# A change to a kernel

A Trainium2 kernel in Tile. Each change is traced through the code before it is run; then its result is given, and at the end why.

## The inputs

From the reference program:

~~~python
D_MODEL = 1024
BATCH = 1
SEQ = 256
DEPTH = 2
GRID_W = 64
CTX_LEN = 256
HEAD_DIM = 128
FNET_GROUPS = 4
FNET_GROUP_DIM = 64
FNET_WIDTH = FNET_GROUPS * FNET_GROUP_DIM
GQA_Q_HEADS = 6
GQA_KV_HEADS = 2
GQA_GROUP = GQA_Q_HEADS // GQA_KV_HEADS
AB_IN_WIDTH = FNET_WIDTH + (GQA_Q_HEADS + 2 * GQA_KV_HEADS) * HEAD_DIM
AB_OUT_WIDTH = FNET_WIDTH + GQA_Q_HEADS * HEAD_DIM
ROPE_THETA = 10000.0
Q_BLOCK = 128
NA_HEADS = 8
NA_WIDTH = NA_HEADS * HEAD_DIM
NA_KH = 8
NA_KW = 16
NA_ROWS_PER_BLOCK = Q_BLOCK // GRID_W
NEG_INF = -1e30
N_EXPERTS = 64
TOP_K = 8
EXPERT_DIM = 256
SHARED_DIM = 256
ROUTE_SCALE = 2.5
MOE_BLOCK = 128
DN_ALPHA = (2 * DEPTH) ** 0.25
DN_BETA = (8 * DEPTH) ** -0.25
N_EVEN = (DEPTH + 1) // 2
N_ODD = DEPTH // 2
LN_EPS = 1e-6
RMS_EPS = 1e-6
kernel_name = "hybrid_fourier_gqa_natten_moe_deepnorm"
_drawn_inputs = setup_inputs
def setup_inputs(seed: int = 0) -> dict:
    key = jax.random.key(seed)
    ks = iter(jax.random.split(key, 32))
    D = D_MODEL
    def nrm(shape, scale):
        return jax.random.normal(next(ks), shape, jnp.float32) * scale
    return {
        "x": nrm((BATCH, SEQ, D), 1.0),
        "c": nrm((BATCH, D), 1.0),
        "ctx": nrm((BATCH, CTX_LEN, D), 1.0),
        "c_ctx": nrm((D,), 1.0),
        "w_mod": nrm((DEPTH, D, 6 * D), 0.5 * D ** -0.5),
        "b_mod": nrm((DEPTH, 6 * D), 0.02),
        "ln1_g": 1.0 + nrm((DEPTH, D), 0.05),
        "ln1_b": nrm((DEPTH, D), 0.02),
        "ln2_g": 1.0 + nrm((DEPTH, D), 0.05),
        "ln2_b": nrm((DEPTH, D), 0.02),
        "ab_w_in": nrm((N_EVEN, D, AB_IN_WIDTH), D ** -0.5),
        "ab_w_fnet": nrm((N_EVEN, FNET_GROUPS, FNET_GROUP_DIM, FNET_GROUP_DIM), FNET_GROUP_DIM ** -0.5),
        "ab_q_norm": 1.0 + nrm((N_EVEN, HEAD_DIM), 0.05),
        "ab_k_norm": 1.0 + nrm((N_EVEN, HEAD_DIM), 0.05),
        "ab_w_out": nrm((N_EVEN, AB_OUT_WIDTH, D), AB_OUT_WIDTH ** -0.5 * DN_BETA),
        "na_w_in": nrm((N_ODD, D, 3 * NA_WIDTH), D ** -0.5),
        "na_rpb": nrm((N_ODD, NA_HEADS, 2 * NA_KH - 1, 2 * NA_KW - 1), 0.5),
        "na_w_out": nrm((N_ODD, NA_WIDTH, D), NA_WIDTH ** -0.5 * DN_BETA),
        "moe_w_router": nrm((DEPTH, D, N_EXPERTS), D ** -0.5),
        "moe_bias": nrm((DEPTH, N_EXPERTS), 0.01),
        "moe_w_gate": nrm((DEPTH, N_EXPERTS, D, EXPERT_DIM), D ** -0.5),
        "moe_w_up": nrm((DEPTH, N_EXPERTS, D, EXPERT_DIM), D ** -0.5),
        "moe_w_down": nrm((DEPTH, N_EXPERTS, EXPERT_DIM, D), EXPERT_DIM ** -0.5 * DN_BETA),
        "sh_w_gate": nrm((DEPTH, D, SHARED_DIM), D ** -0.5),
        "sh_w_up": nrm((DEPTH, D, SHARED_DIM), D ** -0.5),
        "sh_w_down": nrm((DEPTH, SHARED_DIM, D), SHARED_DIM ** -0.5 * DN_BETA),
    }
def setup_inputs(seed=0):
    import zlib
    import numpy as np
    out = dict(_drawn_inputs(seed))
    spreads = {}
    factors = {'ctx': 3.64, 'ab_q_norm': 8.0, 'ab_k_norm': 8.0, 'na_rpb': 8.0}
    for name, (base, spread) in spreads.items():
        noise = np.random.default_rng([zlib.crc32(name.encode()), seed]).standard_normal(out[name].shape)
        drawn = base * np.exp(spread * noise) if base else spread * noise
        out[name] = __import__('jax').numpy.asarray(drawn.astype(out[name].dtype))
    for name, factor in factors.items():
        out[name] = (out[name] * factor).astype(out[name].dtype)
    return out
~~~

## The kernel

This version passes the check below. Parts that the changes do not touch are left out, as marked.

~~~python
import math
from contextlib import ExitStack, nullcontext
from itertools import chain
import numpy as np
import concourse.bass as bass
import concourse.tile as tile
from concourse import mybir
from concourse.bass import ds
from concourse._compat import with_exitstack
F32 = mybir.dt.float32
F32R = mybir.dt.float32r
BF = mybir.dt.bfloat16
I32 = mybir.dt.int32
AF = mybir.ActivationFunctionType
OP = mybir.AluOpType
AX = mybir.AxisListType
PSUM = bass.MemoryType.PSUM
DRAM = bass.MemoryType.DRAM
D = 1024
NTOK = 256
HD = 128
NE = 64
NJ = 8
FF = 256
ALPHA = 4.0 ** 0.25
EPS = 1e-6
SCALE = HD ** -0.5
RSCALE = 2.5
FAR = 512.0
MAXB = 96
NK4 = 13
GRP = 2
SG = 8
class Plan:
    def __init__(self, layer):
        self.rank, self.cap, self.jobs = [], [], []
        if layer == 0:
# ... lines 38 to 49 stand in the diff
                    self.jobs.append([(a, 0, 1, 128), (b, 1, 3, 0)])
                elif kind == "s":
                    self.single(self.col(by[4].pop(0), 4))
                elif kind == "t":
                    a, b, c = self.col(by[3].pop(0), 3), self.col(by[3].pop(0), 3), self.col(by[2].pop(0), 2)
                    self.jobs.append([(a, 0, 3, 0), (b, 3, 1, 0)])
                    self.jobs.append([(b, 0, 2, 32), (c, 2, 2, 0)])
                elif by[1]:
                    self.pack((by[3].pop(0), 3), (by[1].pop(), 1))
                else:
                    self.pair(by[2].pop(0), by[2].pop(0))
        else:
            self.ahead = 4
            self.pair(0, 1)
            self.pair(2, 3)
            two, one = list(range(9, 41)), list(range(41, 64))
            big, three = [4, 5], [6, 7, 8]
            for kind in "ptptspt3ptpt3ptptspt3ptptp":
                if kind == "s":
                    self.single(self.col(big.pop(0), 4))
                elif kind == "3":
                    self.pack((three.pop(), 3), (one.pop(), 1))
                elif kind == "t":
                    self.pack((two.pop(0), 2), (one.pop(), 1), (one.pop(), 1))
                else:
                    self.pair(two.pop(0), two.pop(0))
        assert sorted(self.rank) == list(range(NE))
    def col(self, rank, lanes):
        self.rank.append(rank)
        self.cap.append(32 * lanes)
        return len(self.rank) - 1
    def single(self, c):
        self.jobs.append([(c, 0, 4, 0)])
    def pack(self, *rs):
        lane, job = 0, []
        for r, m in rs:
            job.append((self.col(r, m), lane, m, 0))
            lane += m
        self.jobs.append(job)
    def pair(self, r0, r1):
        self.pack((r0, 2), (r1, 2))
PLANS = [Plan(0), Plan(1)]
NJOB = [len(p.jobs) for p in PLANS]
@with_exitstack
def tile_block(ctx: ExitStack, tc: tile.TileContext, I, out):
    nc = tc.nc
    V, A, G, T, S = nc.vector, nc.scalar, nc.gpsimd, nc.tensor, nc.sync
    const = ctx.enter_context(tc.tile_pool(name="const", bufs=1))
    wp = ctx.enter_context(tc.tile_pool(name="wp", bufs=1))
    keep = ctx.enter_context(tc.tile_pool(name="keep", bufs=1))
    pp = ctx.enter_context(tc.tile_pool(name="pp", bufs=8, space=PSUM))
    dp = ctx.enter_context(tc.tile_pool(name="dp", bufs=1, space=DRAM))
    def bank(dt=F32):
        return pp.tile([128, 512], dt, name="bank", tag="bank")
    def w8(shape, name="w8", dt=F32):
        return wp.tile(shape, dt, name=name, tag="w8", bufs=11)
    def halves(name="half", dt=F32):
        return [w8([128, 4, 512], name, dt) for _ in range(2)]
    def row(w, j):
        return w[j // 4][:, j % 4]
    def two(w, j):
        return w[j // 4][:, j % 4:j % 4 + 2]
    def k4(shape, name="k4", dt=F32):
        return keep.tile(shape, dt, name=name, tag="k4", bufs=NK4)
    def k2(shape, name="k2", dt=F32):
        return keep.tile(shape, dt, name=name, tag="k2", bufs=5)
    def t8(shape, name="t8", dt=F32R):
        return keep.tile(shape, dt, name=name, tag="t8", bufs=4)
    def rows(ap_1d, n, name="row"):
        r = k4([128, D], name)
        G.dma_start(r[:n], bass.AP(tensor=ap_1d.tensor, offset=ap_1d.offset, ap=[[0, n], [1, D]]))
        return r
    def split(o_h, o_l, src, eng=V):
        return A.copy(o_h, src), eng.tensor_sub(o_l, src, o_h.bitcast(F32))
    def mm3(p, xh, xl, wh, wl, first, last):
        T.matmul(p, xh, wh, start=first, stop=False)
        T.matmul(p, xl, wh, start=False, stop=False)
        T.matmul(p, xh, wl, start=False, stop=last)
    class Stream:
        def __init__(self, ahead):
# ... lines 130 to 297 left out
    def spread(col):
        r = k4([128, D], "spread")
        for n in range(2):
            p = bank()
            for k in range(4):
                T.transpose(p[:, k * 128:k * 128 + 128], col[:, 4 * n + k:4 * n + k + 1].to_broadcast([128, 128]), ident)
            A.copy(r[:, n * 512:n * 512 + 512], p)
        return r
    def make_hT(l):
# ... lines 307 to 312 left out
        def scale(j):
            p = ps.pop(j)
# ... lines 315 to 395 left out
        if (id(w), jj) not in ready_parts:
            ready_parts[id(w), jj] = w_parts([128, 2, 512], two(w, jj), eng)
    def project(w, out_mm, tick, n=4, eng=V, nxt=None, within=None):
        ps = [bank() for _ in range(n)]
        for jj in range(0, NJ, 2):
            prefetch(w, jj, eng)
            wh, wl = ready_parts.pop((id(w), jj))
# ... lines 403 to 434 left out
    def mixer_ab(mp, st):
# ... lines 436 to 447 left out
        def mod_quarter(k):
            p = bank()
            for h_, w in enumerate(wm.pop(k)):
# ... lines 451 to 579 left out
        def attention(extra):
            sms, late = {}, None
            for i in range(len(units) + 3):
# ... lines 583 to 590 left out
                if 2 <= i < len(units) + 2:
                    late = attend(*units[i - 2], sms.pop(i - 2))
# ... lines 593 to 663 left out
        def out_split(k):
            w_out_split(wo, k // 4, k % 4, wl_.pop(k))
# ... lines 666 to 689 left out
    def mods_na():
        m = na.pop("mod")
# ... lines 692 to 694 left out
    def mixer_na(mp):
        load = na.pop("load")
# ... lines 697 to 747 left out
        def attention(units):
            sms, late = {}, None
            for i in range(len(units) + 3):
# ... lines 751 to 756 left out
                if 2 <= i < len(units) + 2:
                    late = attend(*units[i - 2], sms.pop(i - 2))
# ... lines 759 to 808 left out
        def out_of(t, mp, mid):
# ... lines 810 to 828 left out
            return pos_.pop(t)
# ... lines 830 to 864 left out
    def moe(l, out_of, nt, mp, pre=lambda: None, post=lambda: None):
        n2 = nt * 128
        pl = PLANS[l]
        NS = pl.ahead
# ... lines 869 to 892 left out
        def experts(cs):
# ... lines 894 to 900 left out
            for c, e in zip(new, es):
                have[c][1] = early.pop(c, None) or expert_dn(c, e)
# ... lines 903 to 919 left out
        def route(t, hp):
# ... lines 921 to 938 left out
            ss = mp.tile([128, 2], F32, name="ss", tag="ss", bufs=2)
            V.scalar_tensor_tensor(sg, sg, 1.0, M[:, t], op0=OP.mult, op1=OP.mult, accum_out=ss[:, 0:1])
            V.reciprocal(ss[:, 1:2], ss[:, 0:1])
            V.tensor_scalar(sg, sg, ss[:, 1:2], RSCALE, op0=OP.mult, op1=OP.mult)
            V.tensor_copy(ws0[:, t], sg[:, :NS])
            sgs[t] = sg
            yield
        def route_T(t):
            p = bank()
            T.transpose(p[:NE, :128], sgs.pop(t), ident)
            A.copy(wT[:, t], p[:NE, :128])
        sgs = {}
        rk = mp.tile([64, 8], F32, name="rk")
        ordi = mp.tile([1, 64], I32, name="ordi")
        wt = mp.tile([128, nt, NE + 2, 5], BF, name="wt")
        pos = mp.tile([128, nt, NE], F32, name="pos")
        ws0 = mp.tile([128, nt, NS], F32, name="ws0")
        G.memset(wt, 0.0)
        for t in range(nt):
            V.tensor_copy(wt[:, t, :NE, 3], pid.to_broadcast([128, NE]))
            G.memset(wt[:, t, :NE, 4], t * 128.0 - FAR)
        def running(dst, m, lo=0, hi=NE):
            p = bank()
            for t in range(nt):
                o = p[:, t * NE + lo:t * NE + hi]
                for u in range(t):
                    T.matmul(o, onesb, m[:, u, lo:hi], start=u == 0, stop=False)
                T.matmul(o, ub, m[:, t, lo:hi], start=t == 0, stop=True)
            V.scalar_tensor_tensor(dst[:, :, lo:hi], p[:, :nt * NE].rearrange("p (t e) -> p t e", t=nt)[:, :, lo:hi],
                                   1.0, m[:, :, lo:hi], op0=OP.add, op1=OP.mult)
        def weight_parts(w, lo, hi):
            for k in range(3):
                V.tensor_copy(wt[:, :, lo:hi, k], w)
                if k < 2:
                    V.tensor_sub(w, w, wt[:, :, lo:hi, k])
        def ranks():
            running(pos, M, 0, NS)
            p = bank()
            for t in range(nt):
                T.matmul(p[:NE, 0:1], M[:, t], onesb[:, 0:1], start=t == 0, stop=t == nt - 1)
            V.scalar_tensor_tensor(rk[:, 0:1], p[:NE, 0:1], rkc[l][:, 0:1], rkc[l][:, 1:2], op0=OP.mult, op1=OP.add)
            route_T(nt - 1)
            weight_parts(ws0, 0, NS)
            yield
            p = bank()
            T.transpose(p[:NE, :NE], rk[:, 0:1].to_broadcast([64, 64]), ident[:64, :64])
            perm = mp.tile([64, 64], F32, name="perm")
            V.tensor_scalar(perm, p[:NE, :NE], rk[:, 0:1], None, op0=OP.is_gt)
            V.reduce_sum(rk[:, 1:2], perm, axis=AX.X)
            V.tensor_scalar(perm, cst[:64, 0], rk[:, 1:2], None, op0=OP.is_equal)
            yield
            p = bank()
            T.matmul(p[0:1, 0:64], pid[:64], perm, start=True, stop=True)
            T.matmul(p[:64, 64:65], perm, pid[:64], start=True, stop=True)
            V.tensor_copy(ordi, p[0:1, 0:64])
            V.tensor_copy(rk[:, 2:3], p[:64, 64:65])
            wr = k2([128, nt, NE], "wr")
            p = bank()
            for t in range(nt):
                T.matmul(p[:, t * NE:t * NE + NE], wT[:, t], perm, start=True, stop=True)
            V.tensor_copy(wr, p[:, :nt * NE].rearrange("p (t e) -> p t e", t=nt))
            V.tensor_scalar(M, wr, 0.0, None, op0=OP.is_gt)
            yield
            running(pos, M, NS, NE)
            weight_parts(wr[:, :, NS:], NS, NE)
            yield
        jobs = pl.jobs
        njob = len(jobs)
        wsl = mp.tile([128, njob], F32, name="wsl")
        tok = mp.tile([128, njob], F32, name="tok")
        idx = mp.tile([128, njob], I32, name="idx")
        sent = range(3, njob - 4, 2) if l == 0 else ()
        idx2 = mp.tile([96, njob], I32, name="idx2")
        def token_index(i_, t_, e_):
            V.tensor_scalar(e_, t_, 0.0, pid[:t_.shape[0]], op0=OP.is_equal, op1=OP.mult)
            V.scalar_tensor_tensor(i_, t_, FAR, e_, op0=OP.add, op1=OP.add)
        def slot_info(sl, w_, t_, i_):
            V.reduce_sum(w_, sl[:, :, 0:3], axis=AX.X)
            V.tensor_add(t_, sl[:, :, 3], sl[:, :, 4])
            if l:
# ... lines 1019 to 1025 stand in the diff
                yield from slots(j0, j1)
                ready[0] = j1
                yield
        def slots(j0, j1):
            n = j1 - j0
            p = bank()
            ohs = {}
            def marks(j):
                ohs[j] = []
                for t in range(nt):
                    oh = mp.tile([128, 128], BF, name="oh", tag="oh", bufs=2 * nt)
                    for c, lane, m, off in jobs[j]:
                        V.tensor_scalar(oh[:, 32 * lane:32 * (lane + m)], ib[:, off:off + 32 * m], pos[:, t, c:c + 1],
                                        None, op0=OP.is_equal)
                    ohs[j].append(oh)
            def second(j):
                c, lane, m, off = jobs[j][1]
                for t, oh in enumerate(ohs[j]):
                    T.matmul(p[:32 * m, 256 + 2 * (j - j0):258 + 2 * (j - j0)], oh[:, 32 * lane:32 * (lane + m)],
                             wt[:, t, c, 3:5], start=t == 0, stop=t == nt - 1)
            def second_index(j):
                m = jobs[j][1][2]
                tk = mp.tile([96, 2], F32, name="tk2", tag="tk2", bufs=2)[:32 * m]
                V.tensor_copy(tk, p[:32 * m, 256 + 2 * (j - j0):258 + 2 * (j - j0)])
                V.tensor_add(tk[:, 0:1], tk[:, 0:1], tk[:, 1:2])
                token_index(idx2[:32 * m, j:j + 1], tk[:, 0:1], tk[:, 1:2])
            marks(j0)
            for j in range(j0, j1):
                if j + 1 < j1:
                    marks(j + 1)
                yield
                c0 = min(sg_[0] for sg_ in jobs[j])
                if j in sent and len(jobs[j]) > 1:
                    second(j)
                for t, oh in enumerate(ohs.pop(j)):
                    T.matmul(p[:, (j - j0) * 15:(j - j0) * 15 + 15], oh, wt[:, t, c0:c0 + 3, :],
                             start=t == 0, stop=t == nt - 1)
            sm = mp.tile([128, SG, 5, 3], F32, name="sm", tag="sm", bufs=1)
            sl = mp.tile([128, SG, 5], F32, name="sl", tag="sl", bufs=1)
            V.tensor_mul(sm[:, :n], p[:, :n * 15].rearrange("p (j c k) -> p j k c", c=3, k=5),
                         jm[:, j0:j1, None, :].to_broadcast([128, n, 5, 3]))
            V.reduce_sum(sl[:, :n], sm[:, :n], axis=AX.X)
            slot_info(sl[:, :n], wsl[:, j0:j1], tok[:, j0:j1], idx[:, j0:j1])
            for j in range(j0, j1):
                if j in sent and len(jobs[j]) > 1:
                    second_index(j)
        def act(p, w):
            a = mp.tile([128, FF], F32, name="a", tag="k1", bufs=4)
            s = mp.tile([128, FF], F32, name="s", tag="k1", bufs=4)
            order["act"] = A.activation(s, p[:, :FF], AF.Silu)
            V.scalar_tensor_tensor(a, s, w, p[:, FF:], op0=OP.mult, op1=OP.mult)
            return a
        def act_sigmoid(p):
            a = mp.tile([128, FF], F32, name="a", tag="k1", bufs=4)
            s = mp.tile([128, FF], F32, name="s", tag="k1", bufs=4)
            A.activation(s, p[:, :FF], AF.Sigmoid)
            V.tensor_mul(s, s, p[:, :FF])
            V.tensor_mul(a, s, p[:, FF:])
            return a
        def act_T(a, passes):
            pt = bank()
            for j in range(2):
                T.transpose(pt[:, j * 128:j * 128 + 128], a.rearrange("s (p j) -> s j p", j=2)[:, j], ident)
            src = pt[:, :256].rearrange("p (j s) -> p j s", j=2)
            if passes == 4:
                aT = mp.tile([128, 2, 128], F32, name="aT", tag="k1", bufs=4)
                A.copy(aT, src)
                return aT
            hl = [mp.tile([128, 2, 128], F32R, name="aT" + n, tag="k1", bufs=4) for n in "hl"]
            split(hl[0], hl[1], src)
            return hl
        def act_mul(p, w, passes):
            return act_T(act(p, w), passes)
        def segments(segs):
            if len(segs) == 1:
                return [(0, slice(0, 128), {})]
            out = []
            for k, (c, lane, m, off) in enumerate(segs):
                w = 2 if all(sg_[1] % 2 == 0 and sg_[2] % 2 == 0 for sg_ in segs) else 1
                for i in range(lane, lane + m, w):
# ... lines 1106 to 1173 left out
        if l == 0:
            xgs = [k4([128, D], f"xg{i}") for i in range(2)]
            for x in xgs:
# ... lines 1177 to 1180 left out
        after = []
# ... lines 1182 to 1204 left out
        def gather(x, idx_col):
            G.indirect_dma_start(out=x, out_offset=None, in_=h2d[:n2, :],
                                 in_offset=bass.IndirectOffsetOnAxis(ap=idx_col, axis=0),
                                 bounds_check=n2 - 1, oob_is_err=False)
# ... lines 1209 to 1225 left out
        def gather_mm(j0):
            two = range(j0, min(j0 + 2, njob))
            oh = k2([128, nt, 2, 128], "ohr", F32R)
            for t in range(nt):
                for j in two:
                    for c, lane, m, off in jobs[j]:
# ... lines 1232 to 1262 left out
        def send(j, ps):
# ... lines 1264 to 1266 left out
            for k, (c, lane, m, off) in enumerate(jobs[j]):
                i_ = (idx2 if k else idx)[:32 * m, j:j + 1]
# ... lines 1269 to 1327 left out
        def last_job(j, sc, g2, add_x):
            segs = jobs[j]
# ... lines 1330 to 1339 left out
            xT = xs.pop(j)
# ... lines 1341 to 1354 left out
        def overflow_blocks():
            n_blk = nc.values_load(nbk[0:1, 0:1], min_val=0, max_val=MAXB)
            with tc.For_i(0, n_blk) as i:
# ... lines 1358 to 1380 left out
                gather(x1, i1)
# ... lines 1382 to 1390 left out
        for sg_ in jobs:
# ... lines 1392 to 1395 left out
        with tc.manual_schedule(engines={mybir.EngineType.SP, mybir.EngineType.PE}):
# ... lines 1397 to 1404 left out
            def route_step(t):
                if t not in routes:
                    routes[t] = route(t, hps.pop(t))
# ... lines 1408 to 1411 left out
            for t in range(nt):
# ... lines 1413 to 1415 left out
                if t == nt - 1:
                    for c in range(1, NS) if l else range(1):
# ... lines 1418 to 1423 left out
            if l == 0:
                for c in range(1, NS):
# ... lines 1426 to 1433 left out
            def slots_until(j):
                while ready[0] < min(j, njob):
                    next(more)
            xs = {}
            if l == 0:
# ... lines 1439 to 1446 left out
                sh_step(0)
                route_step(3)
                sh_step(1, 2, 2)
                route_T(2)
                next(rank)
                sh_step(1, 2)
                slots_until(n0)
                affine()
                for j in range(2):
                    gather(xgs[j], idx[:, j:j + 1])
                next(rank)
                sh_step(3, 3)
                next(rank)
                sh_step(2)
                tr = slots_T(xgs[0], passes[0])
                xs[0] = next(tr)
                for _ in tr:
                    pass
                next(rank)
                sh_step(3)
            else:
                sh_step(0, 0)
                route_step(1)
                sh_step(0)
                route_step(1)
                route_T(0)
                sh_step(0)
                next(rank)
                sh_step(1)
                slots_until(n0)
                gm = gather_mm(0)
                affine()
                both(xs, 0, next(gm))
                next(gm)
                next(rank)
                for _ in gm:
                    pass
                next(rank)
                for c in range(NS, NS + 2):
                    early[c] = expert_dn(c, ds(S.value_load(ordi[0:1, c:c + 1], min_val=0, max_val=NE - 1), 1))
            for j in range(njob - l):
                segs = jobs[j]
                n_grp = 1 if sent and 2 < j < njob - 4 else GRP
                n_piece = -(-2 * nt // GRP)
                experts([sg_[0] for sg_ in segs])
                if j == njob - 1:
                    g2s = [modrow(l, "g2", s) for s in range(nt // 2)]
                    for t in range(nt):
                        xt[t] = k4([128, D], f"xr{t}")
                        S.dma_start(xt[t], xd[t * 128:t * 128 + 128, :])
                ws = [have[sg_[0]] for sg_ in segs]
                if l and j % 2 == 0 and 0 < j < njob - 2:
                    gm = gather_mm(j + 2)
                    both(xs, j + 2, next(gm))
                xT = xs.pop(j)
                if l and j == njob - 2:
                    next(gm, None)
                    g2s = [spread(raw[l][:, 5, 0])]
                if j == njob - 1:
                    for _ in sc:
                        pass
                    pre()
                p = pre_p.pop(j, None) or (gate_up3(xT, ws[0]) if passes[j] == 3 else gate_up(xT, ws, segs))
                if l and j == 0:
                    pre_p[1] = gate_up(xs[1], [have[sg_[0]] for sg_ in jobs[1]], jobs[1])
                a = act(p, wsl[:, j:j + 1])
                if j == njob - 1:
                    root_table()
                    add[0] = fold(g2s)
                if l:
                    if j == 0:
                        next(rank)
                        sh_step(1)
                        slots_until(3)
                        gm = gather_mm(2)
                        both(xs, 2, next(gm))
                        for _ in gm:
                            pass
                        experts((NS, NS + 1))
                        pre_p[2] = gate_up(xs[2], [have[sg_[0]] for sg_ in jobs[2]], jobs[2])
                        sh_step(1, 1)
                    next(gm, None)
                else:
                    if j + 2 < njob:
                        gather(xgs[j % 2], idx[:, j + 2:j + 3])
                    if j + 1 < njob:
                        tr = slots_T(xgs[(j + 1) % 2], passes[j + 1])
                        xs[j + 1] = next(tr)
                        next(tr)
                for _ in range(n_piece // 2):
                    next(sc, None)
                aT = act_T(a, passes[j])
                if l == 0:
                    next(tr, None)
                if l == 0 and j == 0:
                    sh_step(3)
                for _ in range(n_piece - n_piece // 2):
                    next(sc, None)
                ps = down3(aT, ws[0]) if passes[j] == 3 else down(aT, ws, segs)
                if j == 0:
                    for _ in rank:
                        pass
                next(more, None)
                next(more, None)
                slots_until(j + 1 + LA)
                if j >= n0 + 2:
                    next(over, None)
                if l and j == njob - 2:
                    for _ in sc:
                        pass
                    add_x = add[0] = fold(g2s)
                if j in sent:
                    send(j, ps)
                else:
                    grp.append(place(ps, tok[:, j:j + 1]))
                if sent and 0 <= j - (njob - 5) < nt:
                    fetch(j - (njob - 5))
                if len(grp) >= n_grp or j >= njob - 2:
                    for _ in sc:
                        pass
                    sc, grp = scatter(grp), []
            if l:
                last_job(njob - 1, sc, g2s[0], add_x)
                stats()
            else:
                for k, _ in enumerate(sc):
                    if k == 3:
                        stats()
            if l:
                after.extend(spread(lnc[:, k]) for k in range(2))
            post()
        overflow_blocks()
        return x_stats, after
    g2c = []
    def fold_ctx():
        for t in (2, 3):
            V.tensor_mul(acc[t], acc[t], g2c[0])
            V.tensor_add(xt[t], xt[t], acc[t])
        g2c.clear()
    def normalize(st, xs):
        for t, x in enumerate(xs):
            mu, rs = st[t]
            V.tensor_scalar(x, x, mu, rs, op0=OP.subtract, op1=OP.mult)
    def ln2_affine0():
        lg, lb = rows(I["ln2_g"][0], 128), rows(I["ln2_b"][0], 128)
        yield
        for t in range(2):
            V.tensor_mul(xt[t], xt[t], lg)
            yield
            V.tensor_add(xt[t], xt[t], lb)
            yield
    def finish1(st, lg, lb):
        def part(t, r):
            mu, rs = st[t]
            x = xt[t][:, r]
            V.scalar_tensor_tensor(x, x, mu, lg[:, r], op0=OP.subtract, op1=OP.mult)
            return V.scalar_tensor_tensor(x, x, rs, lb[:, r], op0=OP.mult, op1=OP.add)
        nm = const.tile([128, 1], F32, name="nm1")
        mu, rs = st[1]
        x = xt[1][:, 512:]
        V.tensor_scalar(nm, mu, rs, -1.0, op0=OP.mult, op1=OP.mult)
        A.activation(x, x, AF.Identity, bias=nm, scale=rs)
        G.tensor_mul(x, x, lg[:, 512:])
        G.tensor_add(x, x, lb[:, 512:])
        with tc.issue_after(part(0, slice(0, D)).ins):
            S.dma_start(out[0, 0:128, :], xt[0])
            part(1, slice(0, 512))
        S.dma_start(out[0, 128:256, :], xt[1])
    st = Stream(3)
    xt = []
    mix0 = ExitStack()
    mp = mix0.enter_context(tc.tile_pool(name="mix0", bufs=1))
    with tc.manual_schedule(engines={mybir.EngineType.SP, mybir.EngineType.PE}):
        yT, wo = mixer_ab(mp, st)
        st.drain()
        mod_flush()
    def out0(t, mp, mid):
        ps = [bank(), bank()]
        sl = slice(t * 128, t * 128 + 128)
        for j in range(NJ):
            if j == 6:
                mid()
            for n in range(2):
                mm3(ps[n], yT(0, j, sl), yT(1, j, sl), row(wo[n][0], j), row(wo[n][1], j), j == 0, j == NJ - 1)
        return ps
    mix0.close()
    with tc.tile_pool(name="moe0", bufs=1) as mp:
        normalize(moe(0, out0, 4, mp, preload_na, mods_na)[0], xt[:2])
# ... lines 1635 to 1640 left out
def _shape_constants():
    c = {}
    for l, pl in enumerate(PLANS):
# ... lines 1644 to 1647 left out
        m = np.zeros((128, len(pl.jobs), 3), np.float32)
        for j, segs in enumerate(pl.jobs):
            c0 = min(s[0] for s in segs)
            for col, lane, n, _ in segs:
                m[32 * lane:32 * (lane + n), j, col - c0] = 1.0
# ... lines 1653 to 1694 left out
def kernel(**inputs):
# ... lines 1696 to 1703 left out
    for n, a in host.items():
        arrays[f"in_{n}_dram"] = a
        I[n] = nc.dram_tensor(f"in_{n}_dram", a.shape, mybir.dt.from_np(a.dtype), kind="ExternalInput").ap()
    out = nc.dram_tensor("out_0_dram", (1, NTOK, D), F32, kind="ExternalOutput").ap()
# ... lines 1708 to 1711 left out
~~~

## The check

Each version is built for the chip and then run in the instruction-level simulator with its race detector on. The run must end, and the outputs must be finite and agree with the reference within bounds. A version can fail by a data race, a semaphore race, a deadlock, NaN or inf, wrong values, a read of memory that it has not written, or a refusal by the build. The simulator fills memory that was never written with NaN and refuses most reads of bytes that still belong to an earlier tile. Tile gives a tile its slot at its first write; tiles of one tag take their slots in the order in which the code first writes them, while other ready work may be reordered; a deadlock over slots is found when the kernel is built.

## Change 1, to the kernel above

~~~diff
--- before.py
+++ after.py
@@ -38,12 +38,14 @@
             self.ahead = 3
             by = {}
             d = self.ahead
-            for lanes, n in ((5, 2), (4, 6), (3, 22), (2, 29), (1, 2)):
+            for lanes, n in ((5, 2), (4, 6), (3, 22), (2, 28), (1, 3)):
                 by[lanes] = list(range(d, d + n))
                 d += n
             for e in range(self.ahead):
-                self.single(self.col(e, 4))
-            for kind in "ptsptpstp5ptsptpstp5ptsptpstp":
+                self.col(e, 3)
+            a = self.col(by[3].pop(0), 3)
+            self.jobs += [[(0, 0, 3, 0), (1, 3, 1, 0)], [(1, 0, 2, 32), (2, 2, 2, 0)], [(2, 0, 1, 64), (a, 1, 3, 0)]]
+            for kind in "ptsptpstp5ptsptpstp5ptsptpspp":
                 if kind == "5":
                     a, b = self.col(by[5].pop(0), 5), self.col(by[3].pop(0), 3)
                     self.single(a)
@@ -1019,7 +1021,7 @@
                 V.tensor_scalar(i_, t_, FAR, None, op0=OP.add)
             else:
                 token_index(i_, t_, sl[:, :, 0])
-        n0 = max(j for j in range(njob) if jobs[j][0][0] < NS) + 1
+        n0 = min(j for j in range(njob) if jobs[j][-1][0] >= NS)
         group = [0, n0, n0 + 4] + list(range(n0 + 4 + SG, njob, SG)) + [njob]
         def all_slots():
             for j0, j1 in zip(group, group[1:]):
~~~

### Trace

1. Hunk by hunk.
   - Plan(0): lane counts become (2, 28) and (1, 3). Columns 0..2 get 3 lanes each (cap 96). A new column `a` is packed into three hand-written two-segment jobs, and the kind string changes its tail.
   - `n0`: now the first job whose last column is at or beyond NS. It feeds `group`, the pre-loop `slots_until(n0)` and `if j >= n0 + 2`. The tiles reached include `idx`, `wsl`, `tok`, `wt`, `pos` and the PSUM bank in `slots`.

2. Does the layer 0 plan consume every rank? Ranks: 5-lane 3..4, 4-lane 5..10, 3-lane 11..32, 2-lane 33..60, 1-lane 61..63.
   - The string holds 13 p, 8 t, 6 s and two 5.
   - Threes: 1 for `a`, 16 for t, 2 for 5 and 3 for p with a one, giving 22.
   - Ones: 3. Twos: 8 for t plus 10 p at 2, giving 28. Fours: 6.
   - `assert sorted(self.rank) == list(range(NE))` holds. Jobs number 3+13+16+6+4 = 42.

3. Do the hand-written jobs cover their columns?
   - `a` is column 3.
   - Column 0: job 0 lanes 0..2, offset 0.
   - Column 1: job 0 lane 3 at offset 0, then job 1 lanes 0..1 at offset 32, which is 96 slots.
   - Column 2: job 1 lanes 2..3 at offset 0, then job 2 lane 0 at offset 64, also 96.
   - Column 3: job 2 lanes 1..3.
   - Each job spans at most two adjacent columns, so `wt[:, t, c0:c0 + 3, :]` holds them.

4. What is `n0`?
   - Layer 0, NS = 3: last columns of jobs 0, 1, 2 are 1, 2, 3, so `n0` = 2, where the old three singles gave 3.
   - Layer 1, NS = 4: jobs 0 and 1 end at columns 1 and 3 and job 2 begins beyond, so `n0` stays 2.
   - Layer 0's `group` becomes 0, 2, 6, 14, 22, 30, 38, 42.

5. Can slots(0, 2) run early, before the permutation?
   - `marks` reads `pos` at columns 0..2, written by `running(pos, M, 0, NS)`.
   - Job 1 reads `wt` columns 1..3. Column 3 lacks its weight parts, but `G.memset(wt, 0.0)` and the token fields make it finite, and the mask `jm` is zero there for job 1.
   - This early group is sound. Job 2 had to leave it because column 3 needs the later `running(pos, M, NS, NE)`.

6. Who then writes `idx[:, 2]`, and when?
   - The writer is `slot_info(sl[:, :n], wsl[:, j0:j1], tok[:, j0:j1], idx[:, j0:j1])`. For the first group it writes columns 0 and 1 only. Column 2 belongs to group (2, 6).
   - `slots_until` runs `while ready[0] < min(j, njob): next(more)`. With argument 2 it stops at the yield after `ready[0] = j1`, with j1 = 2. Group (2, 6) has not started.

7. Layer 0 from that point:
   - `for j in range(2): gather(xgs[j], idx[:, j:j + 1])` reads columns 0 and 1, both written.
   - The following printed lines advance `rank`, `sh_step` and `slots_T`, none visibly advancing `more`. The `rank` steps write `pos`, `wt`, `ordi` and `M`, but not `idx`.
   - Loop trip j = 0: gate/up, `act(p, wsl[:, 0:1])`, then `if j + 2 < njob: gather(xgs[j % 2], idx[:, j + 2:j + 3])`, which is a read of `idx[:, 2:3]`.
   - The first printed `next(more, None)` and `slots_until(j + 1 + LA)` stand later in the same trip, after `down`.
   - The gather is therefore traced before any write of column 2. Tile orders a read after writes already traced. The later write only becomes a successor of the gather.

8. Does layer 1 share the hole? Its j = 0 branch calls `slots_until(3)` before `gather_mm(2)`, so job 2 is ready there. Layer 0 has no such call. Its old `n0` of 3 was what made column 2 ready.

9. Could an earlier writer initialise `idx`? The printed code has only `idx = mp.tile([128, njob], I32, name="idx")`, with no memset beside it. The bodies of `sh_step`, `experts` and `slots_T` are left out, and so is the setup at lines 1177 to 1180. No printed line fills `idx` or steps `more`. `bounds_check=n2 - 1` limits row numbers but does not make the index bytes written.

10. Middle and last trips: at j = 1 the gather needs column 3, supplied by `slots_until(1 + LA)` if LA is at least 3, which the old j = 1 read equally required. At j = 39 it reads column 41, the last, and j = 40 skips it. Only column 2 is uncovered.

11. Remaining places: `passes` is left out, so whether `gate_up3(xT, ws[0])` could meet a two-segment first job stays open. Counts over 96 go to the overflow path, whose body is mostly hidden.

12. Weighing: the first fault met is layer 0's trip 0 gather taking its row indices from `idx[:, 2:3]` before `slots(2, 6)` writes them. It holds on every schedule, because the code order itself is reversed. The forecast is a refused read of unwritten memory. Wrong values would follow only if a hidden line initialises `idx`.

Verdict before the run: it reads memory that it has not written, or goes out of bounds (chance of passing: 7 in 100).

### Result

The version read memory that it had not written, or went out of bounds.

~~~text
RuntimeError: Attempt to read data for sbuf tensor idx_1825 (id: 259) accessed memory that's potentially conflicting with
  - wos_1421 (line 429, id: 190)
~~~

## Trying a fix

Step 7 found it: trip 0 of layer 0 gathers by `idx[:, 2:3]` before `slots(2, 6)` writes it. Hence `idx_1825` (id 259) is refused over bytes of `wos_1421` (line 429, id 190). The repair requests job `j + 2` just before its gather, keeping `n0` at 2 for the permutation.

~~~diff
--- before.py
+++ after.py
@@ -1531,4 +1531,5 @@
                 else:
                     if j + 2 < njob:
+                        slots_until(j + 3)
                         gather(xgs[j % 2], idx[:, j + 2:j + 3])
                     if j + 1 < njob:
~~~

On trip 0 `slots_until(3)` completes group (2, 6), so column 2 is written first. The fourth printed `next(rank)` before the loop has already supplied `pos` and the weight parts from column 3 on. The slots take one PSUM bank after `act` has read its own, and eight `oh` buffers suffice. Risk remains in the left-out `passes` and expert loading, and in the hand-written jobs, which have not yet run through. Chance of passing: 81 in 100.

The patched version passed the check.

The pass confirms that group (2, 6) can be prepared in trip 0 before its gather; nothing was run on a chip. The patch cures the fault and keeps every line of the change. This group's matmuls now precede trip 0's `act_T` and `down` in the PE order. `slots_until(3)` between the fourth `next(rank)` and the loop is another place for it, which was not run. Later trips gain nothing if LA, not printed, is at least 3: the previous trip's call has then prepared column `j + 2`. With LA at 2, trip 4 would still need the new call, because its gather reads column 6, and trip 3 asks only for `slots_until(6)` while its `next(more, None)` calls stop one short of finishing group (6, 14).

## Why change 1 failed

The rule comes from the check and the message: most reads of bytes that still belong to an earlier tile are refused, and the gather's read of `idx[:, 2:3]` is one of them. In the original passing kernel the same gather stood there, protected by `n0` = 3 from the three singles: its first group filled columns 0..2.

A chip would be harmed (not run): by the code, the indirect DMA would take leftover bytes as row indices, and `bounds_check` limits the range without making them right.

The trace in hindsight. Steps 6 and 7 decided it. One step holds a false requirement. Step 10: "if LA is at least 3, which the old j = 1 read equally required". With groups 0, 2, 6, `slots_until(1 + LA)` fills columns 2 to 5 as soon as LA is 2; only the old groups 0, 3, 7 needed 3 from that call. LA itself is not printed. Step 1 also misplaces `a`: by the diff it sits in the third hand-written job alone, as step 3 has it, and the forecast does not rest on this.

The job, rank and group counts recount correctly. Step 9 rested on left-out lines; the refusal settles that no hidden line had filled the refused bytes. Step 11's doubts about `passes` and the overflow path do not fail the simulator check, since the patched version adds only a `slots_until` call; the chip stays open.

To carry over. When a change shortens the first group of jobs prepared before a loop, check every look-ahead read in the first trip, such as `idx[:, j + 2:j + 3]`, against what that group has written when the read is issued.
